# A change to a kernel

A Trainium2 kernel in raw Bass. Each change is traced through the code before it is run; then its result is given, and at the end why.

## The inputs

From the reference program:

~~~python
D_MODEL = 1024
BATCH = 1
SEQ = 1024
DEPTH = 2
DEC_BATCH = 8
DEC_SEQ = 16
PAST_LEN = 512
CHUNK = 64
QBLOCK = 128
EPS = 1e-6
NEG = -1e30
CONV_W = 256
CONV_K = 3
MLA_HEADS = 4
Q_LORA = 256
KV_LORA = 128
QK_NOPE = 128
QK_ROPE = 64
V_HEAD = 128
MLA_W = MLA_HEADS * V_HEAD
MLA_THETA = 10000.0
MLA_SCALE = (QK_NOPE + QK_ROPE) ** -0.5
SWA_HEADS = 4
SWA_KV_HEADS = 2
SWA_G = SWA_HEADS // SWA_KV_HEADS
SWA_HD = 64
SWA_W = SWA_HEADS * SWA_HD
WINDOW = 128
SWA_CACHE = WINDOW - CHUNK
SWA_THETA = 150000.0
D_MIX = CONV_W + MLA_W + SWA_W
IN_SIZES = (CONV_W, CONV_W, CONV_W, CONV_W,
            Q_LORA, KV_LORA, QK_ROPE, MLA_W,
            SWA_HEADS * SWA_HD, SWA_KV_HEADS * SWA_HD, SWA_KV_HEADS * SWA_HD, SWA_W)
D_IN = sum(IN_SIZES)
kernel_name = "hybrid_stream_conv_mla_swasink_step"
_drawn_inputs = setup_inputs
def setup_inputs(seed: int = 0) -> dict:
    key = jax.random.key(seed)
    ks = jax.random.split(key, 21)
    def nrm(k, shape, scale):
        return jax.random.normal(k, shape, jnp.float32) * scale
    return {
        "x_prompt": nrm(ks[0], (BATCH, SEQ, D_MODEL), 1.0),
        "x_sample": nrm(ks[1], (DEC_BATCH, DEC_SEQ, D_MODEL), 1.0),
        "c_prompt": nrm(ks[2], (BATCH, D_MODEL), 1.0),
        "c_sample": nrm(ks[3], (DEC_BATCH, D_MODEL), 1.0),
        "cache_conv": nrm(ks[4], (DEPTH, DEC_BATCH, CONV_K - 1, CONV_W), 1.0),
        "cache_mla_ckv": nrm(ks[5], (DEPTH, DEC_BATCH, PAST_LEN, KV_LORA), 1.0),
        "cache_mla_krope": nrm(ks[6], (DEPTH, DEC_BATCH, PAST_LEN, QK_ROPE), 1.0),
        "cache_swa_k": nrm(ks[7], (DEPTH, DEC_BATCH, SWA_CACHE, SWA_KV_HEADS, SWA_HD), 1.0),
        "cache_swa_v": nrm(ks[8], (DEPTH, DEC_BATCH, SWA_CACHE, SWA_KV_HEADS, SWA_HD), 1.0),
        "norm_g": 1.0 + nrm(ks[9], (DEPTH, D_MODEL), 0.05),
        "w_mod": nrm(ks[10], (DEPTH, D_MODEL, 3 * D_MODEL), D_MODEL ** -0.5),
        "b_mod": nrm(ks[11], (DEPTH, 3 * D_MODEL), 0.01),
        "w_in": nrm(ks[12], (DEPTH, D_MODEL, D_IN), D_MODEL ** -0.5),
        "conv_w": nrm(ks[13], (DEPTH, CONV_K, CONV_W), CONV_K ** -0.5),
        "q_norm_g": 1.0 + nrm(ks[14], (DEPTH, Q_LORA), 0.05),
        "kv_norm_g": 1.0 + nrm(ks[15], (DEPTH, KV_LORA), 0.05),
        "w_uq": nrm(ks[16], (DEPTH, Q_LORA, MLA_HEADS * (QK_NOPE + QK_ROPE)), Q_LORA ** -0.5),
        "w_ukv": nrm(ks[17], (DEPTH, KV_LORA, MLA_HEADS * (QK_NOPE + V_HEAD)), KV_LORA ** -0.5),
        "swa_sink": nrm(ks[18], (DEPTH, SWA_HEADS), 1.0),
        "w_out": nrm(ks[19], (DEPTH, D_MIX, D_MODEL), D_MIX ** -0.5),
        "final_norm_g": 1.0 + nrm(ks[20], (D_MODEL,), 0.05),
    }
def setup_inputs(seed=0):
    import zlib
    import numpy as np
    out = dict(_drawn_inputs(seed))
    spreads = {}
    factors = {'cache_mla_krope': 3.418, 'q_norm_g': 8.0, 'swa_sink': 8.0}
    for name, (base, spread) in spreads.items():
        noise = np.random.default_rng([zlib.crc32(name.encode()), seed]).standard_normal(out[name].shape)
        drawn = base * np.exp(spread * noise) if base else spread * noise
        out[name] = __import__('jax').numpy.asarray(drawn.astype(out[name].dtype))
    for name, factor in factors.items():
        out[name] = (out[name] * factor).astype(out[name].dtype)
    return out
~~~

## The kernel

This version passes the check below. Parts that the changes do not touch are left out, as marked.

~~~python
import numpy as np
import concourse.bass as bass
from concourse import mybir
F32 = mybir.dt.float32
F32R = mybir.dt.float32r
BF16 = mybir.dt.bfloat16
ACT = mybir.ActivationFunctionType
ALU = mybir.AluOpType
AX = mybir.AxisListType
P = 128
D = 1024
KD = D // P
DEPTH = 2
SEQ, NB, TS = 1024, 8, 16
NTOK = SEQ + NB * TS
TILES = NTOK // P
ST = TILES - 1
PAST = 512
BLK = 384
NBLK = NTOK // BLK
D_IN = 2752
EPS = 1e-6
NEG = -1e30
HEADS = 4
MLA_SCALE = (128 + 64) ** -0.5
SWA_SCALE = 64 ** -0.5
CH = 64
CONVW = 256
KV_KR, Q_LAT, SK_SV, S_Q, S_G, M_G0, M_G1, CV_H, CV_C, CV_B, CV_G = range(11)
PAIRS = [(1280, 192), (1024, 256), (2240, 256), (1984, 256), (2496, 256), (1472, 256), (1728, 256),
         (0, 256), (512, 256), (256, 256), (768, 256)]
NIN, NOUT = 2 * len(PAIRS), KD
ORDER_B = (6, 7, 2, 3, 4, 5, 0, 1)
NSUM = NIN + 2 * NOUT
# ... lines 35 to 41 stand in the diff
    loads = [("in", i) for i in range(2, len(PAIRS))] + [("uq", 0), ("ukv", 0)]
    loads += [("gate", i) for i in range(N_GATE)]
    loads += [] if last else [("next", i) for i in range(N_SHIFT_SCALE)]
# ... lines 45 to 58 left out
V_G, V_BMOD, V_QG, V_KVG, V_CONV, V_ROWS = 0, 8, 32, 34, 35, 41
# ... lines 60 to 67 left out
def plan_attention():
    groups, job, unit = [], 0, 0
    def add(kind, idx, jobs, keys):
        nonlocal job, unit
        units = len(keys)
        groups.append(dict(kind=kind, idx=idx, jobs=list(range(job, job + jobs)), keys=keys,
                           units=list(range(unit, unit + units))))
        job += jobs
        unit += units
    for kind, i in ORDER:
# ... lines 78 to 82 left out
GROUPS, NJOBS, NUNITS = plan_attention()
GROUP_OF = {j: g for g in GROUPS for j in g["jobs"]}
# ... lines 85 to 132 left out
    return done
TENSOR_STEPS = steps(TENSOR_ORDER, range(HEADS * NBLK), ())
SCALAR_STEPS = steps(SCALAR_ORDER, range(0, HEADS * NBLK, 2), [n for n in range(NUNITS) if COPIER[n] == 0])
# ... lines 136 to 142 stand in the diff
    def at(self, layer, k):
        return layer * self.per + k + self.first
class Lane:
    def __init__(self, eng, layer, own=None):
        self.eng, self.layer, self.own, self.count = eng, layer, own, {}
    def link(self, ins, sig=None):
        sig = sig or self.own
        ins.then_inc(sig.sem, 1)
        begun = sig.per - sig.first if self.layer == -1 else 0
        self.count[sig.name] = self.count.get(sig.name, begun) + 1
        self.eng.wait_ge(sig.sem, sig.at(self.layer, self.count[sig.name]))
def build(nc, io):
    H_AT, X_AT, G_AT, RAW_AT, SPL_AT, TAB_AT, ZT_AT, SM_AT = (
        0, 73728, 115200, 152064, 168448, 184832, 194048, 203424)
    base = -(-nc.sbuf_base // 32) * 32
    def at(name, off, shape, dt=F32):
        return nc.alloc_sbuf_tensor_at(name, shape, dt, offset=base + off)
# ... lines 160 to 164 left out
    cq = at("cq", X_AT, [P, 2, NTOK])
    ckvT = at("ckvT", X_AT + 9216, [P, NTOK])
# ... lines 167 to 172 left out
    mix = at("mix", G_AT, [P, KD, NTOK])
    sq_0 = at("sq_0", G_AT, [P, NBLK, KD, BLK])
    r_all = at("r_all", ZT_AT + 2048, [P, NTOK])
    raw = at("raw", RAW_AT, [P, 2, KD, 256])
    w_hi = [at(f"w_hi{s}", SPL_AT + 8192 * s, [P, KD, P], F32R) for s in range(2)]
    w_lo = [at(f"w_lo{s}", SPL_AT + 8192 * s + 4096, [P, KD, P], F32R) for s in range(2)]
    for s in range(4):
        w_hi.append(at(f"w_hi{2 + s}", G_AT + 8192 * s, [P, KD, P], F32R))
# ... lines 181 to 186 stand in the diff
    modrow = at("modrow", H_AT + 72704, [P, 256])
    cq_hi = at("cq_hi", X_AT + 23040, [P, 2, NTOK], F32R)
    cq_lo = at("cq_lo", X_AT, [P, 2, NTOK], F32R)
# ... lines 190 to 223 left out
    def sm(name, shape, dt=F32):
        size = int(np.prod(shape[1:])) * (2 if dt == BF16 else 4)
        t = at(name, small[0], shape, dt)
        small[0] += -(-size // 32) * 32
        return t
    ident = sm("ident", [P, P])
    ones = sm("ones", [P, 1])
    mhalf = sm("mhalf", [P, TILES])
    vec = sm("vec", [P, V_ROWS])
    convc = sm("convc", [P, 2, 2 * NB])
    mod = sm("mod", [P, 3, KD, 1 + NB])
    amul = sm("amul", [P, KD, 1 + NB])
    cT = sm("cT", [P, KD, 32])
    pick = sm("pick", [P, 1 + NB])
    sink = sm("sink", [P, 2, HEADS])
    nsink = sm("nsink", [P, 2, HEADS])
    state = sm("state", [P, 2, 2 + 2 * NB])
    edge = sm("edge", [P, 2 * CH], BF16)
    mean = sm("mean", [P, TILES])
# ... lines 243 to 248 stand in the diff
    esink = sm("esink", [P, SLOTS, HEADS])
    psum_p = sm("psum_p", [P, SLOTS, HEADS])
    rinv = sm("rinv", [P, SLOTS, HEADS])
    fin_g = sm("fin_g", [P, KD])
    o_rows = sm("o_rows", [P, P])
    assert base + small[0] <= nc.sbuf_usable_end, (base + small[0], nc.sbuf_usable_end)
    ckv_hi = at("ckv_hi", TAB_AT, [P, NTOK], F32R)
    ckv_lo = at("ckv_lo", TAB_AT + 4608, [P, NTOK], F32R)
# ... lines 257 to 262 left out
    psum = nc.alloc_psum_tensor("psum", [P, 8, 512], F32)
    modw = [[at(f"modw{half}{i}", H_AT + 18432 * half + 36864 * i, [P, 4, 2, 512]) for i in range(2)] for half in range(2)]
    x_kept = nc.dram_tensor("x_scratch", (P, KD, NTOK), F32).ap()
    def sg(name, per=0, first=0):
        return Signal(nc, name, per, first)
# ... lines 268 to 281 left out
    lat_acc = sg("latent_squares_added", 1)
# ... lines 283 to 299 left out
    z_done = sg("chunk_summed", NSUM, 1)
    z_act = sg("chunk_read_by_scalar", len(ACT_CHUNKS))
# ... lines 302 to 312 stand in the diff
    turn_T = sg("latents_turned", 3)
    turn_c = sg("latents_copied", 3)
# ... lines 315 to 318 left out
    q_hi = sg("queries_hi_ready", ST - SPLIT_FROM)
    q_lo = sg("queries_lo_ready", ST - SPLIT_FROM)
# ... lines 321 to 332 left out
    negmax = sg("negmax_ready", NJOBS)
# ... lines 334 to 386 left out
    def b3(t):
        return t.rearrange("p (n t) -> p n t", t=BLK)
    def blk(n):
        return slice(n * BLK, (n + 1) * BLK)
    def spread(ap, n):
        return ap.unsqueeze(2).broadcast_to([ap.shape[0], ap.shape[1], n])
    def tile(t):
        return slice(t * P, (t + 1) * P)
# ... lines 395 to 419 left out
    def s_view(j):
        b = banks_of(j)
        return psum[:, b[0]:b[-1] + 1, :].rearrange("p a b -> p (a b)")[:, 0:job_width(j)]
# ... lines 423 to 427 left out
    def p_view(j):
        return probs(j)[:, 0:job_width(j)]
# ... lines 430 to 441 left out
    with nc.Block() as block:
        @block.sync
        def _(sp):
            sp.dma_start(ident[:], io["c_ident"]).then_inc(s_const.sem, 16)
            sp.dma_start(craw[:], io["cT"]).then_inc(s_c.sem, 16)
            sp.dma_start(x[:, :, blk(0)], io["xT"][:, :, blk(0)]).then_inc(s_x[0].sem, 16)
# ... lines 448 to 456 left out
            for n in range(1, NBLK):
                sp.dma_start(x[:, :, blk(n)], io["xT"][:, :, blk(n)]).then_inc(s_x[n].sem, 16)
# ... lines 459 to 468 left out
            def layer(L, last):
                lane = Lane(sp, L)
                loads, plan, _ = plans[last]
                def free(x):
                    kind, i = x
                    if kind in ("in", "out", "again"):
                        sp.wait_ge(lo_w.sem, lo_w.at(lane.layer, 2 * i + {"in": 0, "out": NIN, "again": NIN + NOUT}[kind]))
# ... lines 476 to 483 left out
                def load(x):
                    kind, i = x
# ... lines 486 to 502 left out
                    else:
                        cols = slice(256 * i, 256 * i + 256)
# ... lines 505 to 524 left out
                for x_ in loads[:len(PAIRS) - 2]:
# ... lines 526 to 528 left out
                    elif x_ == ("in", CV_H):
                        sp.wait_ge(svt_c.sem, svt_c.at(lane.layer, 3))
# ... lines 531 to 535 left out
                for i in range(2):
                    sp.dma_start(sv_s[i][0:CH], io["cache_swa_v"][L, i]).then_inc(sws_in.sem, 16)
                    for j in range(4):
                        b = 4 * i + j
                        sp.dma_start(sv_s[i][CH:OWN_KEYS, j, :], sv[TS * b:TS * b + TS, ST, :]).then_inc(sws_in.sem, 16)
                sp.wait_ge(score_p.sem, score_p.at(lane.layer, 6))
# ... lines 542 to 548 stand in the diff
                sp.dma_start(io["swa_v"][L], sv[:, ST - 1:TILES, :]).then_inc(outs.sem, 16)
                sp.wait_ge(z_dve.sem, z_dve.at(lane.layer, 2 * CV_B + 1))
                sp.dma_start(io["conv_stateT"][L], state[:]).then_inc(outs.sem, 16)
                sp.wait_ge(pv_p.sem, pv_p.at(lane.layer, TILES))
# ... lines 553 to 555 left out
                place = {step: n for n, step in enumerate(TENSOR_STEPS)}
# ... lines 557 to 571 left out
                sp.wait_ge(uv_mm.sem, uv_mm.at(lane.layer, TILES - 1))
# ... lines 573 to 581 left out
                for k in range(KD):
                    sp.wait_ge(z_dve.sem, z_dve.at(lane.layer, NIN + k + 1))
# ... lines 584 to 586 left out
                for j, k in enumerate(ORDER_B):
                    sp.wait_ge(z_dve.sem, z_dve.at(lane.layer, NIN + NOUT + j + 1))
# ... lines 589 to 606 left out
        def _(pool):
            pool.memset(ones[:], 1.0).then_inc(s_cst.sem, 1)
# ... lines 609 to 623 left out
            def rstd_b(lane, final=False):
# ... lines 625 to 627 left out
                pool.tensor_tensor(rstd[:, TILES_A:TILES], mean[:, TILES_A:TILES], mhalf[:, TILES_A:TILES], ALU.pow)\
                    .then_inc(rstd_x.sem, 1)
            def layer(L, last):
# ... lines 631 to 637 stand in the diff
                    pool.tensor_tensor(rstdl[:, i, :], meanl[:, i, :], mhalf[:], ALU.pow).then_inc(lat_rstd.sem, 1)
                add_squares(lane, sq_a, 0)
                rstd_a(lane)
                add_squares(lane, sq_b, KD)
            def first_root(n):
                pool.wait_ge(s_mean.sem, n + 1)
                ts = slice(3 * n, 3 * n + 3)
                pool.tensor_tensor(rstd[:, ts], mean[:, ts], mhalf[:, ts], ALU.pow).then_inc(s_rstd.sem, 1)
# ... lines 646 to 661 left out
        def _(pe):
# ... lines 663 to 733 left out
            def layer(L, last):
# ... lines 735 to 751 left out
                def chunk(c, s):
                    pe.wait_ge(lo_w.sem, lo_w.at(lane.layer, c - 1))
                    pe.wait_ge(z_dve.sem, z_dve.at(lane.layer, c - 1))
# ... lines 755 to 766 left out
                def layer_0_in():
                    def quarter(n, q):
                        pe.wait_ge(lo_h.sem, FIRST.index((n, q)) + 1)
# ... lines 770 to 796 left out
                def first_in():
# ... lines 798 to 812 left out
                    pe.wait_ge(z_dve.sem, z_dve.at(lane.layer, 0))
# ... lines 814 to 818 left out
                def first_out():
                    pe.wait_ge(z_dve.sem, z_dve.at(lane.layer, NIN))
# ... lines 821 to 830 left out
                def out_a(k):
                    pe.wait_ge(lo_w.sem, lo_w.at(lane.layer, NIN + k - 1))
                    pe.wait_ge(z_dve.sem, z_dve.at(lane.layer, NIN + k - 1))
                    s = k % 2
                    products(w_slot(NIN + k), [(n, 3 * s + n) for n in range(2)], range(KD)).then_inc(z_done.sem, 1)
                def out_b(j, spread=False):
# ... lines 837 to 842 left out
                    if j >= 2:
                        pe.wait_ge(z_dve.sem, z_dve.at(lane.layer, NIN + NOUT + j - 1))
# ... lines 845 to 853 left out
                if L == 0:
                    layer_0_in()
# ... lines 856 to 872 stand in the diff
                    else:
                        pe.wait_ge(z_dve.sem, z_dve.at(lane.layer, 2 * SK_SV + 2))
# ... lines 875 to 894 stand in the diff
                    pe.wait_ge(z_dve.sem, z_dve.at(lane.layer, c - 1))
                    for n in range(NBLK):
                        mm = products(s, [(n, 3 * s + n)], range(KD))
# ... lines 898 to 915 stand in the diff
                        for b in range(NB):
                            i, strip = b // 4, slice(32 * (b % 4), 32 * (b % 4) + 32)
                            for kv, half in enumerate(HALVES):
# ... lines 919 to 921 left out
                    for i in range(2 if t < ST else 0):
# ... lines 923 to 962 left out
                def turned(n):
                    if n == 1:
                        pe.wait_ge(gated_p.sem, gated_p.at(lane.layer, TILES))
# ... lines 966 to 978 left out
                for c in range(2 * SPLIT_AFTER + 2, NIN - 1):
                    t, s = c - LOCAL_FROM, c % 2
                    pe.wait_ge(lo_w.sem, lo_w.at(lane.layer, c - 1))
                    pe.wait_ge(z_dve.sem, z_dve.at(lane.layer, c - 1))
# ... lines 983 to 989 left out
                pe.wait_ge(z_dve.sem, z_dve.at(lane.layer, NIN - 2))
# ... lines 991 to 1006 left out
                def q_rope(m):
                    n, j = divmod(m, 2)
                    if m == 0:
                        pe.wait_ge(up_lo.sem, up_lo.at(lane.layer, 1))
                        pe.wait_ge(z_dve.sem, z_dve.at(lane.layer, NIN - 1))
                    elif m == 3:
                        pe.wait_ge(z_dve.sem, z_dve.at(lane.layer, NIN))
# ... lines 1014 to 1121 left out
                def turn_back(i):
                    pe.wait_ge(own_out.sem, own_out.at(lane.layer, i + 1))
                    pe.transpose(psum[:, 6, P:2 * P], o_rows[:], ident[:]).then_inc(own_T.sem, 1)
# ... lines 1125 to 1170 left out
                for k in range(2, NOUT):
                    if k == 5:
                        pe.wait_ge(uv_ok.sem, uv_ok.at(lane.layer, TILES))
# ... lines 1174 to 1185 left out
        def _(act):
            act.wait_ge(s_c.sem, 16)
            act.activation(csil[:], craw[:], ACT.Tanh, scale=0.5).then_inc(s_cs.sem, 1)
            for n in range(NBLK):
                act.wait_ge(s_x[n].sem, 16)
                for ks in (slice(0, 4), slice(4, 8)):
                    act.activation(sq_0[:, n, ks], x[:, ks, blk(n)], ACT.Square).then_inc(s_sq.sem, 1)
            act.wait_ge(s_cT.sem, 1)
            def first_roots(n):
                act.wait_ge(s_bc.sem, n + 1)
                act.activation(r_all[:, blk(n)], psum[:, 3 + n, 0:BLK], ACT.Copy).then_inc(s_rc.sem, 1)
# ... lines 1197 to 1206 left out
            def first_modulate(lane, n, q):
                cols = slice(n * BLK, min(n * BLK + BLK, SEQ))
# ... lines 1209 to 1211 left out
                for k in (2 * q, 2 * q + 1) if n == NBLK - 1 else (2 * q + 1,):
                    ins = act.activation(x[:, k, cols], x[:, k, cols], ACT.Identity, bias=mod[:, 0, k, 0:1],
                                         scale=amul[:, k, 0:1])
                lane.link(ins)
                act.wait_ge(s_h.sem, FIRST.index((n, q)) + 1)
                lane.link(act.activation(h_hi[:, ks, blk(n)], x[:, ks, blk(n)], ACT.Copy), hi_h)
            def modulate(lane, n, half):
                cols = slice(n * BLK, min(n * BLK + BLK, SEQ))
                ks = slice(4 * half, 4 * half + 4)
                scaled_wait(lane, n, half)
                for k in range(4 * half, 4 * half + 4):
                    ins = act.activation(scaled[:, k, cols], scaled[:, k, cols], ACT.Identity, bias=mod[:, 0, k, 0:1],
                                         scale=amul[:, k, 0:1])
# ... lines 1225 to 1239 left out
            def layer(L, last):
# ... lines 1241 to 1243 left out
                def split_w(c, load=None):
                    (s, count), src, view = w_views(c, last, load)
                    act.wait_ge(w_in[s].sem, w_in[s].at(lane.layer, count))
                    lane.link(act.activation(view(w_hi[w_slot(c)]), src, ACT.Copy), hi_w)
                def rotate(src, pick, sig):
                    for i, (a, b) in enumerate(QUADS):
                        ins = act.activation(pick(rot[a:a + 32, :]), src[b:b + 32], ACT.Copy)
                        lane.link(ins, sig if i == 3 else None)
                def chunk(c):
                    pair, j = divmod(c, 2)
# ... lines 1254 to 1260 stand in the diff
                            act.wait_ge(x_out_a.sem, x_out_a.at(lane.layer, 0))
                            act.wait_ge(x_out_b.sem, x_out_b.at(lane.layer, 0))
                        act.wait_ge(lo_h.sem, lo_h.at(lane.layer, 2))
                        for a, half in enumerate(HALVES):
                            lane.link(act.activation(b3(krT[half]), z[HALVES[1 - a]], ACT.Copy), z_act if a else None)
                        act.wait_ge(z_dve.sem, z_dve.at(lane.layer, c + 1))
                        rotate(krT, lambda r: r, kr_rot)
                    elif (pair, j) in ((SK_SV, 0), (S_Q, 0), (S_Q, 1)):
                        n = {(SK_SV, 0): 1, (S_Q, 0): 2, (S_Q, 1): 3}[(pair, j)]
                        act.wait_ge(roped.sem, roped.at(lane.layer, n))
                        rotate(z, b3, z_act)
# ... lines 1272 to 1278 stand in the diff
                        dst = (rot, svT)[j]
                        lane.link(act.activation(b3(dst[:]), z, ACT.Tanh, scale=0.5), z_act)
# ... lines 1281 to 1294 left out
                def local_exps(t):
# ... lines 1296 to 1299 left out
                    for h in range(HEADS):
                        w = P if t < ST else OWN_KEYS
                        act.activation(probs_p[t % 2][:, h, 0:w], local_s[:, h // 2, P * (h % 2):P * (h % 2) + w], ACT.Exp,
                                       bias=nmax[:, s, h:h + 1], scale=SWA_SCALE, accum_out=psum_p[:, s, h:h + 1])
                    lane.link(act.activation(esink[:, s, :], esink[:, s, :], ACT.Exp), expd_p)
                for c in range(NIN):
# ... lines 1306 to 1309 left out
                    if c in ACT_CHUNKS:
                        chunk(c)
                    if 0 <= t <= ST:
                        local_copy(t)
                    if 0 <= t + 1 <= ST:
# ... lines 1315 to 1327 stand in the diff
                        lane.link(act.activation(w_uqr_hi[:], w_uqr[:], ACT.Copy), up_hi)
                        act.wait_ge(pv_p.sem, pv_p.at(lane.layer, TILES))
                        for n in range(3):
                            act.wait_ge(turn_T.sem, turn_T.at(lane.layer, n + 1))
                            w = 4 if n < 2 else 1
                            lane.link(act.activation(ckv[:, 4 * n:4 * n + w, :],
                                                     psum[:, 7 - n % 2, 0:P * w].rearrange("p (t c) -> p t c", c=P), ACT.Copy),
# ... lines 1335 to 1339 left out
                act.wait_ge(z_dve.sem, z_dve.at(lane.layer, NIN))
                def turn_query(m):
                    act.wait_ge(qr_mm.sem, qr_mm.at(lane.layer, m + 1))
                    act.wait_ge(roped.sem, roped.at(lane.layer, max(4, m + 2)))
                    rotate(psum[:, rope_bank(m), 0:BLK], lambda r: r[:, blk(m % 3)], qr_rot)
                def latent_query(m):
                    n, h = divmod(m, HEADS)
                    act.wait_ge(qa_mm.sem, qa_mm.at(lane.layer, m + 1))
                    lane.link(act.activation(qa[:, h, blk(n)], psum[:, latent_bank(m), 0:BLK], ACT.Copy), qa_c)
                def exps(j):
                    s = slot_of(j)
# ... lines 1351 to 1357 stand in the diff
                        act.wait_ge(pv.sem, pv.at(lane.layer, g["units"][-1] + 1))
                        at_ = P_ORDER.index(g["idx"])
                        if at_ >= 2:
                            act.wait_ge(uv_mm.sem, uv_mm.at(lane.layer, at_ - 1))
                        lane.link(act.activation(oL[:, at_ % 2], psum[:, 6, :].rearrange("p (h t) -> p h t", h=HEADS),
                                                 ACT.Copy), ol_c)
                    else:
                        act.wait_ge(own_T.sem, own_T.at(lane.layer, g["idx"] + 1))
                        cols = slice(2 * TS * g["idx"], 2 * TS * (g["idx"] + 1))
# ... lines 1367 to 1381 left out
                def split_q(t):
                    if t - 2 >= SPLIT_FROM:
                        act.wait_ge(score.sem, score.at(lane.layer, GROUPS[INDEX["p", t - 2]]["jobs"][-1] + 1))
                    elif t % 2 == 1:
                        act.wait_ge(pv_p.sem, pv_p.at(lane.layer, TILES))
# ... lines 1387 to 1399 left out
                def out_half(i):
                    n, half = OUT_HALVES[i]
                    if i == 0:
                        act.wait_ge(score.sem, score.at(lane.layer, NJOBS))
                        act.wait_ge(pt_T.sem, pt_T.at(lane.layer, GROUPS[INDEX["p", ST - 2]]["units"][-1] + 1))
# ... lines 1405 to 1408 left out
                    act.wait_ge(uv_ok.sem, uv_ok.at(lane.layer, (3, 6, TILES)[n]))
# ... lines 1410 to 1445 left out
                for k in range(NOUT):
                    act.wait_ge(z_dve.sem, z_dve.at(lane.layer, NIN + k + 1))
# ... lines 1448 to 1450 left out
                def squares_b(*js):
                    for j in js:
                        act.wait_ge(z_dve.sem, z_dve.at(lane.layer, NIN + NOUT + j + 1))
# ... lines 1454 to 1492 left out
        def _(dve):
            dve.wait_ge(s_const.sem, 16)
            dve.tensor_tensor(pick[:], ident[:, 0:1 + NB], ident[:, 32:33 + NB], ALU.add).then_inc(s_pick.sem, 1)
# ... lines 1496 to 1500 left out
            dve.scalar_tensor_tensor(csil[:], csil[:], 1.0, craw[:], ALU.add, ALU.mult).then_inc(s_cs.sem, 1)
# ... lines 1502 to 1560 left out
            def first_add(n):
                dve.wait_ge(s_sq.sem, 2 * n + 2)
                before.link(dve.tensor_tensor(sq_0[:, n, 0:4], sq_0[:, n, 0:4], sq_0[:, n, 4:8], ALU.add))
                dve.tensor_tensor(sq_0[:, n, 0:2], sq_0[:, n, 0:2], sq_0[:, n, 2:4], ALU.add).then_inc(s_add.sem, 1)
            def first_mean(n):
                dve.wait_ge(s_sum.sem, n + 1)
                ts = slice(3 * n, 3 * n + 3)
                dve.tensor_scalar(mean[:, ts], psum[:, n, 0:3], 1.0 / D, EPS, ALU.mult, ALU.add).then_inc(s_mean.sem, 1)
# ... lines 1569 to 1576 left out
            def first_modulate(n, q):
                first_scaled(dve, n, q)
                cols = slice(n * BLK, min(n * BLK + BLK, SEQ))
# ... lines 1580 to 1588 left out
            def first_lo(n, q):
                ks = slice(2 * q, 2 * q + 2)
                dve.wait_ge(hi_h.sem, FIRST.index((n, q)) + 1)
# ... lines 1592 to 1638 left out
            dve.sem_inc(z_dve.sem, 1)
            def layer(L, last):
# ... lines 1641 to 1643 left out
                tt = lambda *a, sig=None: lane.link(dve.tensor_tensor(*a), sig)
                stt = lambda *a, sig=None: lane.link(dve.scalar_tensor_tensor(*a), sig)
                ts = lambda *a, sig=None: lane.link(dve.tensor_scalar(*a), sig)
                cp = lambda *a, sig=None: lane.link(dve.tensor_copy(*a), sig)
# ... lines 1648 to 1682 left out
                def local_gate(t):
                    dve.wait_ge(pv_p.sem, pv_p.at(lane.layer, t + 1))
                    dve.wait_ge(score_p.sem, score_p.at(lane.layer, min(t + 2, TILES)))
# ... lines 1686 to 1689 left out
                for c in range(NIN):
# ... lines 1691 to 1695 left out
                    pair, j = divmod(c, 2)
                    z = zset(c)
                    if c == NIN - 1:
                        dve.wait_ge(up_hi.sem, up_hi.at(lane.layer, 1))
                        tt(cq_lo[:], cq[:], cq_hi[:].bitcast(F32), ALU.subtract)
                        tt(w_uqr_lo[:], w_uqr[:], w_uqr_hi[:].bitcast(F32), ALU.subtract, sig=up_lo)
                    dve.wait_ge(z_done.sem, z_done.at(lane.layer, c + 1))
# ... lines 1703 to 1709 stand in the diff
                        cp(b3(svT[:]), z, sig=z_dve)
                    elif pair in (KV_KR, SK_SV, S_Q):
                        dve.wait_ge(tab_in.sem, tab_in.at(lane.layer, 0 if pair == KV_KR else 16))
                        out = {KV_KR: krT[:], SK_SV: skT[:], S_Q: sqT[:, j, :]}[pair]
                        if pair == KV_KR:
                            tt(b3(out), z, b3(out), ALU.add, sig=z_dve)
                            dve.wait_ge(kr_rot.sem, kr_rot.at(lane.layer, 1))
                            tt(out, out, tab[:, 0, :], ALU.mult)
                        else:
                            tt(b3(out), z, b3(tab[:, 0, :]), ALU.mult, sig=z_dve)
                        tt(rot[:], rot[:], tab[:, 1, :], ALU.mult)
                        tt(out, out, rot[:], ALU.add, sig=roped)
                    elif pair in (S_G, M_G0, M_G1):
# ... lines 1723 to 1729 stand in the diff
                        y = mix[:, j, :]
                        if j == 0:
                            dve.wait_ge(svt_T.sem, svt_T.at(lane.layer, 3))
                        lane.link(dve.memset(up[:, 0:2], 0.0))
                        cp(us[:, :, 0:2], convc[:, j, :].rearrange("p (b t) -> p b t", t=2))
                        tt(up[:, 2:2 + 2 * BLK].rearrange("p (n t) -> p n t", t=BLK), z[:, 0:2, :],
                           y[:, 0:2 * BLK].rearrange("p (n t) -> p n t", t=BLK), ALU.mult)
                        tt(up[:, 2 + 2 * BLK:2 + SEQ], z[:, 2, 0:SEQ - 2 * BLK], y[:, 2 * BLK:SEQ], ALU.mult)
# ... lines 1738 to 1748 left out
                    elif pair == CV_B:
                        tt(b3(mix[:, j, :]), z, b3(mix[:, j, :]), ALU.mult, sig=z_dve)
                    else:
                        r = (rot, svT)[j]
                        stt(b3(r[:]), b3(r[:]), 1.0, z, ALU.add, ALU.mult, sig=z_dve)
                        if j:
                            for k in range(2):
                                dve.wait_ge(mq_h.sem, mq_h.at(lane.layer, k + 1))
                                tt(mq_lo[:, k], psum[:, 6 + k, :].rearrange("p (h c) -> p h c", h=HEADS),
# ... lines 1758 to 1778 stand in the diff
                    if 0 <= t + 1 <= ST:
                        local_maxima(t + 1)
                        local_normalise(t + 1)
                dve.wait_ge(tab_in.sem, tab_in.at(lane.layer, 32))
                def rope_query(m):
                    n, j = divmod(m, 2)
                    dve.wait_ge(qr_rot.sem, qr_rot.at(lane.layer, m + 1))
                    rope(qr[:, j, blk(n)], psum[:, rope_bank(m), 0:BLK], tab[:, 0, blk(n)], tab[:, 1, blk(n)], rot[:, blk(m % 3)],
# ... lines 1787 to 1791 left out
                def sample_queries():
                    for s, half in enumerate(HALVES):
                        for a in range(2):
                            ins = dve.tensor_copy(
# ... lines 1796 to 1799 left out
                    for a in range(2):
                        cp(qas[:, :, 32 * a:32 * a + 32].rearrange("p b (j t) -> p b j t", j=2),
                           qa[:].rearrange("p (j a) t -> p a j t", a=2)[:, a, :, SEQ:NTOK]
                           .rearrange("p j (b t) -> p b j t", t=TS), sig=qas_ok)
                def maxima(j):
                    s = slot_of(j)
                    dve.wait_ge(score.sem, score.at(lane.layer, j + 1))
                    if GROUP_OF[j]["kind"] == "mla_p":
# ... lines 1808 to 1814 stand in the diff
                    g = GROUP_OF[j]
                    if g["kind"] == "mla_s":
                        if g["idx"]:
                            dve.wait_ge(own_out.sem, own_out.at(lane.layer, g["idx"]))
# ... lines 1819 to 1891 left out
                dve.wait_ge(uv_mm.sem, uv_mm.at(lane.layer, TILES))
# ... lines 1893 to 2042 left out
~~~

## The check

Each version is built for the chip and then run in the instruction-level simulator with its race detector on. The run must end, and the outputs must be finite and agree with the reference within bounds. A version can fail by a data race, a semaphore race, a deadlock, NaN or inf, wrong values, a read of memory that it has not written, or a refusal by the build. The simulator fills memory that was never written with NaN and refuses most reads of bytes that still belong to an earlier tile.

## Change 1, to the kernel above

~~~diff
--- before.py
+++ after.py
@@ -35,7 +35,8 @@
 NSPLIT = NIN + NOUT + 2
 TILES_A = 6
 COLS_A = TILES_A * P
-ACT_CHUNKS = [c for c in range(NIN) if c // 2 in (KV_KR, Q_LAT, S_Q, S_G, M_G0, M_G1, CV_G) or c == 2 * SK_SV]
+ACT_CHUNKS = [c for c in range(NIN) if c // 2 in (KV_KR, Q_LAT, S_Q, S_G, M_G0, M_G1, CV_G) and c or c == 2 * SK_SV]
+Q_SQUARED = ACT_CHUNKS.index(2 * Q_LAT + 1) + 1
 SPLIT_AFTER = S_G + 1
 N_SHIFT_SCALE, N_GATE = 8, 4
 def plan_loads(last):
@@ -136,7 +137,7 @@
 VECTOR_STEPS = steps(VECTOR_ORDER, range(1, HEADS * NBLK, 2), [n for n in range(NUNITS) if COPIER[n] == 1])
 N_STORES = 5
 Y_ENDS = 8
-DVE_STEPS, ACT_STEPS = 222, 56
+DVE_STEPS, ACT_STEPS = 224, 58
 class Signal:
     def __init__(self, nc, name, per, first=0):
         self.sem, self.per, self.name, self.first = nc.alloc_semaphore(name), per, name, first
@@ -181,6 +182,8 @@
         w_lo.append(at(f"w_lo{2 + s}", G_AT + 8192 * s + 4096, [P, KD, P], F32R))
     sq_a = [at(f"sq_a{i}", ZT_AT + 3072 * i, [P, COLS_A]) for i in range(3)]
     sq_b = [at(f"sq_b{i}", a, [P, BLK]) for i, a in enumerate((G_AT + 32768, G_AT + 34304, X_AT + 38400))]
+    lat_t = at("lat_t", G_AT, [P, TILES, P])
+    lat_junk = at("lat_junk", G_AT + 4 * 4 * NTOK, [P, TILES, P])
     tmp_s = at("tmp_s", G_AT + 35840, [P, P])
     w_uqr = at("w_uqr", RAW_AT + 8192, [P, 2, 2 * P])
     modrow0 = at("modrow0", H_AT + 34816, [P, 2, 256])
@@ -243,6 +246,7 @@
     rstd = sm("rstd", [P, TILES])
     meanl = sm("meanl", [P, 2, TILES])
     rstdl = sm("rstdl", [P, 2, TILES])
+    q_scale = sm("q_scale", [P, 2, TILES])
     qrs = sm("qrs", [P, PAIRS_S, 64])
     smax = sm("smax", [P, SLOTS, HEADS])
     nmax = sm("nmax", [P, SLOTS, HEADS])
@@ -302,11 +306,18 @@
     z_dve = sg("chunk_read_by_vector", NSUM, 1)
     roped = sg("rope_done", 4 + 2 * NBLK)
     kr_rot = sg("key_rope_rotated", 1)
-    lat_sum = sg("latents_summed", 1)
+    raw_T = sg("raw_latents_turned", 3)
+    raw_c = sg("raw_latents_copied", 3)
+    lat_sq = sg("latent_squares_summed", 1)
+    qsq_T = sg("query_squares_turned", 3)
+    qsq_r = sg("query_squares_summed", 3)
     lat_mean = sg("latent_means_ready", 2)
     lat_rstd = sg("latent_rstds_ready", 2)
-    lat_bc = sg("latent_rstds_spread", 2 * NBLK)
-    lat_ok = sg("latents_normed", 2 * NBLK)
+    lat_n = sg("turned_latents_normed", 1)
+    lat_T = sg("latents_turned_back", 3)
+    lat_c = sg("latents_normed", 3)
+    q_bc = sg("sample_query_rstds_spread", 1)
+    q_ok = sg("sample_queries_normed", 1)
     svt_T = sg("swa_values_turned", 3)
     svt_c = sg("swa_values_copied", 3)
     w_uv_in = sg("w_uv_landed", 16)
@@ -542,7 +553,7 @@
                 sp.dma_start(sk_s[:], io["cache_swa_kT"][L]).then_inc(sws_in.sem, 16)
                 load(("uq", 0))
                 load(("ukv", 0))
-                sp.wait_ge(lat_ok.sem, lat_ok.at(lane.layer, 2 * NBLK))
+                sp.wait_ge(lat_c.sem, lat_c.at(lane.layer, 3))
                 sp.dma_start(io["mla_ckvT"][L], ckvT[:]).then_inc(outs.sem, 16)
                 sp.dma_start(io["mla_kropeT"][L], krT[0:64, :]).then_inc(outs.sem, 16)
                 sp.dma_start(io["swa_kT"][L], skT[:, SEQ - CH:NTOK]).then_inc(outs.sem, 16)
@@ -631,7 +642,7 @@
                 lane = Lane(pool, L)
                 if L:
                     rstd_b(lane)
-                pool.wait_ge(z_act.sem, z_act.at(lane.layer, 2 * Q_LAT + 2))
+                pool.wait_ge(z_act.sem, z_act.at(lane.layer, Q_SQUARED))
                 pool.tensor_tensor(mix[:, 1, :], mix[:, 1, :], mix[:, 5, :], ALU.add).then_inc(lat_acc.sem, 1)
                 for i in range(2):
                     pool.wait_ge(lat_mean.sem, lat_mean.at(lane.layer, i + 1))
@@ -856,17 +867,40 @@
                 else:
                     first_in()
                 chunks(2, 2 * SPLIT_AFTER)
-                def latent_sums(i):
-                    if i == 0:
-                        pe.wait_ge(z_act.sem, z_act.at(lane.layer, 2 * Q_LAT + 2))
+                def raw_turn(n):
+                    if n:
+                        pe.wait_ge(raw_c.sem, raw_c.at(lane.layer, n))
+                    else:
                         pe.wait_ge(lo_h.sem, lo_h.at(lane.layer, 2))
+                    for i in range(4 if n < 2 else 1):
+                        mm = pe.transpose(psum[:, 6, tile(i)], ckvT[:, tile(4 * n + i)], ident[:])
+                    mm.then_inc(raw_T.sem, 1)
+                def squares_turn(n):
+                    if n == 2:
+                        pe.wait_ge(lat_acc.sem, lat_acc.at(lane.layer, 1))
+                    elif n == 0:
+                        pe.wait_ge(raw_c.sem, raw_c.at(lane.layer, 3))
+                        pe.wait_ge(qsq_r.sem, qsq_r.at(lane.layer, 1))
                     else:
-                        pe.wait_ge(lat_acc.sem, lat_acc.at(lane.layer, 1))
-                    for t in range(TILES):
-                        mm = pe.matmul(psum[:, 6, 16 * i + t:16 * i + t + 1], mix[:, i, tile(t)], ones[:],
-                                       start=True, stop=True)
-                    if i:
-                        mm.then_inc(lat_sum.sem, 1)
+                        pe.wait_ge(svt_c.sem, svt_c.at(lane.layer, 3))
+                    for i in range(4) if n < 2 else (1,):
+                        mm = pe.transpose(psum[:, 6 + n % 2, tile(i)], mix[:, 1, tile(4 * n + i if n < 2 else ST)], ident[:])
+                    mm.then_inc(qsq_T.sem, 1)
+                def turn_latents(n):
+                    if n == 0:
+                        pe.wait_ge(lat_n.sem, lat_n.at(lane.layer, 1))
+                    if n < 2:
+                        pe.wait_ge(qsq_r.sem, qsq_r.at(lane.layer, n + 2))
+                    else:
+                        pe.wait_ge(lat_c.sem, lat_c.at(lane.layer, 1))
+                    for i in range(4 if n < 2 else 1):
+                        mm = pe.transpose(psum[:, 6 + n % 2, tile(i)], lat_t[:, 4 * n + i, :], ident[:])
+                    mm.then_inc(lat_T.sem, 1)
+                def sample_query_spread():
+                    pe.wait_ge(lat_rstd.sem, lat_rstd.at(lane.layer, 2))
+                    pe.wait_ge(lat_c.sem, lat_c.at(lane.layer, 2))
+                    pe.matmul(psum[:, 7, 0:P], rstdl[:, 1, ST:TILES].broadcast_to([P, P]), ident[:], start=True, stop=True)\
+                        .then_inc(q_bc.sem, 1)
                 def turn_values(n):
                     if n:
                         pe.wait_ge(svt_c.sem, svt_c.at(lane.layer, n))
@@ -875,20 +909,6 @@
                     for i in range(4 if n < 2 else 1):
                         mm = pe.transpose(psum[:, 7, tile(i)], svT[:, tile(4 * n + i)], ident[:])
                     mm.then_inc(svt_T.sem, 1)
-                def latent_spread(m):
-                    i, n = divmod(m, NBLK)
-                    pe.wait_ge(lat_rstd.sem, lat_rstd.at(lane.layer, i + 1))
-                    if m == 0:
-                        pe.wait_ge(lat_mean.sem, lat_mean.at(lane.layer, 2))
-                    elif m == 1:
-                        pe.wait_ge(svt_c.sem, svt_c.at(lane.layer, 3))
-                    else:
-                        pe.wait_ge(lat_ok.sem, lat_ok.at(lane.layer, m - 1))
-                    for t in range(3):
-                        mm = pe.matmul(psum[:, 6 + m % 2, tile(t)],
-                                       rstdl[:, i, 3 * n + t:3 * n + t + 1].broadcast_to([P, P]), ident[:],
-                                       start=True, stop=True)
-                    mm.then_inc(lat_bc.sem, 1)
                 for c in (2 * SPLIT_AFTER, 2 * SPLIT_AFTER + 1):
                     s = c % 2
                     pe.wait_ge(lo_w.sem, lo_w.at(lane.layer, c - 1))
@@ -898,18 +918,26 @@
                         if n == NBLK - 1:
                             mm.then_inc(z_done.sem, 1)
                         if s == 0:
-                            if n < 2:
-                                latent_sums(n)
+                            raw_turn(n)
+                            if n == 2:
+                                squares_turn(2)
                             turn_values(n)
+                        elif n == 0:
+                            squares_turn(0)
+                            squares_turn(1)
+                        elif n == 1:
+                            turn_latents(0)
+                            turn_latents(1)
                         else:
-                            latent_spread(2 * n)
-                            latent_spread(2 * n + 1)
+                            turn_latents(2)
+                            sample_query_spread()
                 def local_scores(t):
                     if t:
                         pe.wait_ge(expd_p.sem, expd_p.at(lane.layer, t))
                     else:
                         pe.wait_ge(roped.sem, roped.at(lane.layer, 4))
-                        pe.wait_ge(lat_ok.sem, lat_ok.at(lane.layer, 2 * NBLK))
+                        pe.wait_ge(lat_c.sem, lat_c.at(lane.layer, 3))
+                        pe.wait_ge(q_ok.sem, q_ok.at(lane.layer, 1))
                     if t == ST:
                         pe.wait_ge(sws_in.sem, sws_in.at(lane.layer, 16 * (3 + NB)))
                         pe.wait_ge(own_k.sem, own_k.at(lane.layer, 1))
@@ -1254,7 +1282,7 @@
                     z = zset(c)
                     act.wait_ge(z_done.sem, z_done.at(lane.layer, c + 1))
                     if pair in (KV_KR, Q_LAT) and (pair, j) != (KV_KR, 1):
-                        k = {0: 0, 2: 1, 3: 5}[c]
+                        k = {2: 1, 3: 5}[c]
                         lane.link(act.activation(b3(mix[:, k, :]), z, ACT.Square), z_act)
                     elif (pair, j) == (KV_KR, 1):
                         if L:
@@ -1272,7 +1300,7 @@
                     elif pair in (S_G, M_G0, M_G1):
                         k = {S_G: 6, M_G0: 2, M_G1: 4}[pair] + j
                         if pair == M_G1:
-                            act.wait_ge(lat_sum.sem, lat_sum.at(lane.layer, 1))
+                            act.wait_ge(lat_acc.sem, lat_acc.at(lane.layer, 1))
                         lane.link(act.activation(b3(mix[:, k, :]), z, ACT.Tanh, scale=0.5), z_act)
                     elif pair == CV_G:
                         act.wait_ge(z_dve.sem, z_dve.at(lane.layer, 2 * CV_B + 2))
@@ -1315,13 +1343,27 @@
                         local_exps(t + 1)
                     if c == 2 * SPLIT_AFTER - 1:
                         for n in range(3):
+                            w = 4 if n < 2 else 1
+                            act.wait_ge(raw_T.sem, raw_T.at(lane.layer, n + 1))
+                            lane.link(act.activation(lat_t[:, 4 * n:4 * n + w, :],
+                                                     psum[:, 6, 0:P * w].rearrange("p (t c) -> p t c", c=P), ACT.Copy),
+                                      raw_c)
                             act.wait_ge(svt_T.sem, svt_T.at(lane.layer, n + 1))
-                            w = 4 if n < 2 else 1
                             lane.link(act.activation(sv[:, 4 * n:4 * n + w, :],
                                                      psum[:, 7, 0:P * w].rearrange("p (t c) -> p t c", c=P), ACT.Copy),
                                       svt_c)
+                            for t in range(4 * n, 4 * n + w):
+                                ins = act.activation(lat_junk[:, t, :], lat_t[:, t, :], ACT.Square,
+                                                     accum_out=meanl[:, 0, t:t + 1])
+                            lane.link(ins, lat_sq if n == 2 else None)
+                    if c == 2 * SPLIT_AFTER:
+                        for n in range(3):
+                            act.wait_ge(lat_T.sem, lat_T.at(lane.layer, n + 1))
+                            cols = slice(4 * P * n, min(4 * P * (n + 1), NTOK))
+                            lane.link(act.activation(ckvT[:, cols], psum[:, 6 + n % 2, 0:cols.stop - cols.start], ACT.Copy,
+                                                     scale=vec[:, V_KVG:V_KVG + 1]), lat_c)
                     if c == NIN - 2:
-                        act.wait_ge(lat_ok.sem, lat_ok.at(lane.layer, 2 * NBLK))
+                        act.wait_ge(q_ok.sem, q_ok.at(lane.layer, 1))
                         lane.link(act.activation(cq_hi[:], cq[:], ACT.Copy))
                         s_uq, count = plans[last][1][("uq", 0)]
                         act.wait_ge(w_in[s_uq].sem, w_in[s_uq].at(lane.layer, count))
@@ -1351,7 +1393,9 @@
                     act.wait_ge(negmax.sem, negmax.at(lane.layer, j + 1))
                     if SLOT_FREE[j] is not None:
                         act.wait_ge(pt_T.sem, pt_T.at(lane.layer, SLOT_FREE[j] + 1))
-                    lane.link(act.activation(p_view(j), s_view(j), ACT.Exp, bias=nmax[:, s, 0:1], scale=MLA_SCALE,
+                    g = GROUP_OF[j]
+                    scale = q_scale[:, 0, g["idx"]:g["idx"] + 1] if g["kind"] == "mla_p" else MLA_SCALE
+                    lane.link(act.activation(p_view(j), s_view(j), ACT.Exp, bias=nmax[:, s, 0:1], scale=scale,
                                              accum_out=psum_p[:, s, 0:1]), expd)
                 def out(g):
                     if g["kind"] == "mla_p":
@@ -1703,7 +1747,7 @@
                     if c in ACT_CHUNKS:
                         dve.wait_ge(z_act.sem, z_act.at(lane.layer, ACT_CHUNKS.index(c) + 1))
                     if pair == KV_KR and j == 0:
-                        ts(b3(ckvT[:]), z, vec[:, V_KVG:V_KVG + 1], None, ALU.mult, sig=z_dve)
+                        cp(b3(ckvT[:]), z, sig=z_dve)
                     elif pair == Q_LAT:
                         ts(b3(cq[:, j, :]), z, vec[:, V_QG + j:V_QG + j + 1], None, ALU.mult, sig=z_dve)
                     elif pair == SK_SV and j == 1:
@@ -1723,7 +1767,7 @@
                         k = {S_G: 6, M_G0: 2, M_G1: 4}[pair] + j
                         stt(b3(mix[:, k, :]), b3(mix[:, k, :]), 1.0, z, ALU.add, ALU.mult, sig=z_dve)
                     elif pair == CV_H:
-                        dve.wait_ge(lat_sum.sem, lat_sum.at(lane.layer, 1))
+                        dve.wait_ge(lat_T.sem, lat_T.at(lane.layer, 3))
                         cp(b3(mix[:, j, :]), z, sig=z_dve)
                     elif pair == CV_C:
                         up, us = u[:, j, 0:2 + SEQ], u[:, j, 2 + SEQ:].rearrange("p (b t) -> p b t", t=TS + 2)
@@ -1758,21 +1802,25 @@
                                    mq_hi[:, k].bitcast(F32), ALU.subtract, sig=mq_l)
                         stt(mix[:, j, :], r[:], 0.5, mix[:, j, :], ALU.mult, ALU.mult, sig=conv_ok if j else None)
                     if c == 2 * SPLIT_AFTER - 1:
-                        dve.wait_ge(lat_sum.sem, lat_sum.at(lane.layer, 1))
-                        for i, width in enumerate((128, 256)):
-                            ts(meanl[:, i, :], psum[:, 6, 16 * i:16 * i + TILES], 1.0 / width, EPS, ALU.mult, ALU.add,
-                               sig=lat_mean)
+                        dve.wait_ge(lat_sq.sem, lat_sq.at(lane.layer, 1))
+                        ts(meanl[:, 0, :], meanl[:, 0, :], 1.0 / 128, EPS, ALU.mult, ALU.add, sig=lat_mean)
                     if c == 2 * SPLIT_AFTER:
-                        for i in range(2):
-                            for n in range(NBLK):
-                                m = NBLK * i + n
-                                dve.wait_ge(lat_bc.sem, lat_bc.at(lane.layer, m + 1))
-                                r = psum[:, 6 + m % 2, 0:BLK]
-                                if i == 0:
-                                    tt(ckvT[:, blk(n)], ckvT[:, blk(n)], r, ALU.mult, sig=lat_ok)
-                                else:
-                                    tt(cq[:, :, blk(n)], cq[:, :, blk(n)], r.unsqueeze(1).broadcast_to([P, 2, BLK]),
-                                       ALU.mult, sig=lat_ok)
+                        for i, n in enumerate((2, 0, 1)):
+                            dve.wait_ge(qsq_T.sem, qsq_T.at(lane.layer, i + 1))
+                            a, w = (P, 1) if n == 2 else (0, 4)
+                            lane.link(dve.tensor_reduce(meanl[:, 1, 4 * n:4 * n + w],
+                                                        psum[:, 6 + n % 2, a:a + P * w].rearrange("p (t c) -> p t c", c=P),
+                                                        AX.X, ALU.add), qsq_r)
+                            if n == 2:
+                                dve.wait_ge(lat_rstd.sem, lat_rstd.at(lane.layer, 1))
+                                tt(lat_t[:], lat_t[:], spread(rstdl[:, 0, :], P), ALU.mult, sig=lat_n)
+                        ts(meanl[:, 1, :], meanl[:, 1, :], 1.0 / 256, EPS, ALU.mult, ALU.add, sig=lat_mean)
+                        dve.wait_ge(lat_rstd.sem, lat_rstd.at(lane.layer, 2))
+                        for a, sign in enumerate((1, -1)):
+                            ts(q_scale[:, a, :], rstdl[:, 1, :], sign * MLA_SCALE, None, ALU.mult)
+                        dve.wait_ge(q_bc.sem, q_bc.at(lane.layer, 1))
+                        tt(cq[:, :, SEQ:NTOK], cq[:, :, SEQ:NTOK], psum[:, 7, 0:P].unsqueeze(1).broadcast_to([P, 2, P]),
+                           ALU.mult, sig=q_ok)
                     t = c - LOCAL_FROM
                     if 0 <= t <= ST:
                         local_gate(t)
@@ -1808,7 +1856,9 @@
                         w = job_width(j)
                         lane.link(dve.memset(s_view(j)[0:CH, w - CH:w], NEG))
                     lane.link(dve.tensor_reduce(smax[:, s, 0:1], s_view(j), AX.X, ALU.max))
-                    ts(nmax[:, s, 0:1], smax[:, s, 0:1], -MLA_SCALE, None, ALU.mult, sig=negmax)
+                    g = GROUP_OF[j]
+                    scale = q_scale[:, 1, g["idx"]:g["idx"] + 1] if g["kind"] == "mla_p" else -MLA_SCALE
+                    ts(nmax[:, s, 0:1], smax[:, s, 0:1], scale, None, ALU.mult, sig=negmax)
                 def normalise(j):
                     s = slot_of(j)
                     dve.wait_ge(expd.sem, expd.at(lane.layer, j + 1))
~~~

### Trace

1. The diff in order.
   - `ACT_CHUNKS` loses chunk 0, and `Q_SQUARED` is new.
   - `DVE_STEPS` goes 222 to 224, and `ACT_STEPS` 56 to 58.
   - `lat_t` lies at G_AT, over `mix[:,0]`. `lat_junk` lies at G_AT+18432, over `mix[:,4]`.
   - `q_scale` is new, [P,2,9].
   - The latent signals are replaced.
   - SP waits on `lat_c`, and the Pool wait on `z_act` is renumbered.
   - PE gets `raw_turn`, `squares_turn`, `turn_latents` and `sample_query_spread` on banks 6 and 7. `latent_sums` and `latent_spread` go.
   - ACT drops the chunk 0 square, M_G1 waits on `lat_acc`, and there are new blocks at c=9 and c=10.
   - MLA prompt exps and maxima take a per-query scale.
   - DVE copies raw `ckvT`, CV_H waits on `lat_T`, and the c=9 and c=10 blocks are new.

2. Chunk numbering. SPLIT_AFTER is 5, so the split chunks are 10 and 11. `A and c or c == 4` parses as (A and c) or c==4, giving [1,2,3,4,6,...,13,20,21]. Q_SQUARED is index(3)+1 = 3. By the third `z_act`, chunks 1, 2 and 3 are read, so `mix[:,1]` and `mix[:,5]` hold squares before Pool adds them. The key 0 dropped from `{2: 1, 3: 5}` is never used now.

3. Step constants. DVE own-lane links added: the two `q_scale` lines, each `ts` without `sig`, so 222+2 = 224. ACT own-lane links added: the squares for n=0 and n=1 (n=2 goes to `lat_sq`), so 56+2 = 58. Per-layer counts: raw_T, raw_c, qsq_T, qsq_r, lat_T and lat_c 3 each; lat_mean and lat_rstd 2; lat_sq, lat_n, q_bc and q_ok 1. All agree.

4. Does dropping the ACT read of chunk 0 free its banks too early? DVE alone reads that `z` now and increments `z_dve`, on which PE waits. It closes.

5. Aliases. `lat_t` is 9*128*4 = 4608 bytes, exactly `mix[:,0]`. The next writer is CV_H j=0, after `dve.wait_ge(lat_T.sem, lat_T.at(lane.layer, 3))`, so the PE reads are over. `mix[:,1]` is rewritten at chunk 15, after DVE has seen all three `qsq_T`. `lat_junk` covers `mix[:,4]`, next written by ACT itself at chunk 12 after linked squares. `mix[:,5]` is read by Pool, and M_G1 waits on `lat_acc`. Earlier `w_hi`/`w_lo` contents there were already overwritten in part by `mix[:,5]` at chunk 3 (slot s=2 ends at 24576, `mix[:,5]` starts at 23040).

6. Does the exchange deadlock? PE at c=10 runs raw_turn(0), values(0), raw_turn(1) after raw_c 1, values(1) after svt_c 1, and so on. ACT at c=9 runs in the same alternation. `lat_sq` follows the third trip, DVE gives lat_mean 1, Pool gives lat_rstd 1, and DVE finishes chunk 10, takes qsq_T 1 and gives qsq_r 1 and lat_n. At c=11, n=0, PE needs raw_c 3, qsq_r 1 and svt_c 3; at n=1 lat_n, qsq_r 2 and 3; at n=2 lat_c 1, then lat_rstd 2 and lat_c 2. ACT enters its c=10 block after `chunk(10)`, which DVE needs for chunk 10. No cycle shows. The weight-split position is left out, but ACT already waited on PE of chunk c+1 at c=9, and DVE at c=10.

7. Arithmetic. The squares precede the gain, so 1/256 and 1/128 are right. Queries are linear in `cq`, so a positive per-row factor may move into the score scale; row p of tile idx matches `rstdl[:,1,idx]`. `nmax` uses the same factor negated. Sample columns 1024:1152 of `cq` are scaled explicitly and keep MLA_SCALE. `ckvT` gets `scale=vec[:, V_KVG:V_KVG + 1]` on latent partitions after the turn back. An ACT scale and a DVE scalar of shape [P,1] in fp32 are legal.

8. Consumers of the new `ckvT`. SP waits on `lat_c` 3. PE waits on `lat_c` 3 and `q_ok` in `local_scores(0)`. ACT wrote it and linked. DVE readers are left out, but anything after a `pv_p` wait inherits PE's `lat_c` 3.

9. Bank 7. Values n=2 is read by ACT before svt_c 3, squares_turn(1) waits for it, turn_latents(1) waits for qsq_r 3, and sample_query_spread waits for lat_c 2. Each user waits for the previous reader.

10. Bank 6, trip by trip. raw_turn(1) waits for raw_c 1, raw_turn(2) for raw_c 2. squares_turn(0) waits for raw_c 3 and qsq_r 1. turn_latents(0) waits for qsq_r 2, turn_latents(2) for lat_c 1. `squares_turn(2)` remains.

11. Is squares_turn(2) ordered against the ACT read of raw_turn(2)? raw_turn(2) writes `psum[:, 6, 0:128]` and raises raw_T to 3. ACT, waiting on raw_T 3, then reads `psum[:, 6, 0:P * w]` with w=1 for raw_c 3. The next PE call is `squares_turn(2)`, whose only wait is `lat_acc` 1, reached from chunk 3 squares long before. It transposes into `psum[:, 6, tile(1)]`, columns 128 to 255 of the same bank on all 128 partitions. No wait on raw_c 3 stands between. The bytes are disjoint, but the Trainium skill's PSUM page states that a TensorE write and a ScalarE read of one bank and quadrant at once collide even at disjoint columns, and asks for guarding by bank.

12. Can they meet in time? PE's n=2 products lie between raw_c 2 and raw_turn(2), during which ACT finishes svt_c 2 and four 128-wide squares, so ACT may well be idle at raw_T 3 when PE goes straight on to the next transpose. Also, DVE's first `tensor_reduce` reads bank 6 columns 128:256 on qsq_T 1. It follows lat_sq through the c=9 block, and lat_sq follows raw_c 3 in ACT order, so that DVE read is ordered. Only the PE write against the ACT read is open.

13. Weighing. Counts, aliases, arithmetic and waits elsewhere close. The open pair is the bank 6 transpose beside the unfinished ACT copy, unordered on every schedule at bank granularity. If ordering were judged by bytes alone, columns 0:128 and 128:256 would not clash and the version would pass. The forecast is a PSUM bank conflict, with real room for a pass.

Verdict before the run: it fails with a data race (chance of passing: 42 in 100).

### Result

The version failed with a data race.

~~~text
PsumBankConflict: PSUM bank conflict (core 0): Activation READ(psum) and the earlier PE WRITE(psum) both use PSUM bank 6, partitions 0-31, and nothing orders them: the earlier instruction is PE instruction #881 and engine Activation is only synchronized with PE instructions through #880.
Prior Instruction I-1107 :  PE Matmult wait:S[latent_squares_added]>=1 out=[dt.float32@psum_set+3200:[[4096, 128], [1, 128]]] in=[dt.float32@ident_129_set:[[128, 128], [1, 128]], dt.float32@mix_63_set+2176:[[9216, 128], [1, 128]]] start_tensor_calc=True stop_tensor_calc=True is_transpose=True tile_size=(128, 128) tile_position=(0, 0)  update:S[query_squares_turned]++1
Current Instruction I-7077 : ACT Activation wait:S[raw_latents_turned]>=3 out=[dt.float32@lat_t_85_set+1024:[[1152, 128], [1, 128]]] in=[dt.float32@psum_set+3072:[[4096, 128], [1, 128]], 0, 1, 0] func=ActivationFunctionType.Copy  update:S[raw_latents_copied]++1
~~~

## Trying a fix

Step 11 found it: I-1107 is `squares_turn(2)`, PE #881, writing bank 6 at 3200; I-7077 is the `raw_c` 3 copy reading at 3072, synchronized only through #880, `raw_turn(2)`. The transpose must wait for `raw_c` 3; `squares_turn(0)` already waits, too late.

~~~diff
--- before.py
+++ after.py
@@ -879,4 +879,5 @@
                     if n == 2:
                         pe.wait_ge(lat_acc.sem, lat_acc.at(lane.layer, 1))
+                        pe.wait_ge(raw_c.sem, raw_c.at(lane.layer, 3))
                     elif n == 0:
                         pe.wait_ge(raw_c.sem, raw_c.at(lane.layer, 3))
~~~

The transpose now follows the ACT copy. No cycle arises: `raw_c` 3 needs `raw_T` 3 and `svt_T` 2, both raised by PE before this wait. Counts and space stay as they were. The other printed users of banks 6 and 7 wait for their readers. What remains is a fault in left-out lines, or in values, that the early stop hid. Chance of passing: 83 in 100.

The patched version passed the check.

The run bears out that the wait closes the bank 6 conflict without a deadlock; the patched version was not run on a chip. The patch cures the fault and gives up the overlap of that transpose with the ACT copy; the `raw_c` 3 wait in `squares_turn(0)` is now spare. "The other printed users of banks 6 and 7 wait for their readers" outruns the print: for example, `raw_turn(0)` waits for `lo_h` 2, whose tie to earlier readers lies in left-out lines.

## Why change 1 failed

The deciding rule, applied by the check and stated by the Trainium skill's PSUM page, is that accesses by two engines to one bank and quadrant need an order even at disjoint columns. Before the change `latent_sums` filled bank 6 and raised `lat_sum` after its last matmul, while the value copies that ACT made in its block at c=9 read bank 7. The PSUM page measured the collision error and wrong read data; the failing version was not run on a chip.

The trace in hindsight. The forecast was right, and step 11 decided it.

One false step, 12: "PE's n=2 products lie between raw_c 2 and raw_turn(2)". They follow `turn_values(1)`, which waits for `svt_c` 1; the wait for `raw_c` 2 stands inside `raw_turn(2)`, after the products. ACT being idle was therefore a guess. Step 1 is loose: `lat_acc`, `lat_mean` and `lat_rstd` are kept, and ACT's block at c=9 and DVE's blocks at c=9 and c=10 are changed rather than new.

Steps 6 and 8 rested partly on left-out lines, the weight splits and DVE readers of `ckvT`. The failing run settles step 13's open doubt: order between two engines' accesses to PSUM is judged by bank and partitions, not by bytes. The patched version keeps the step constants and aliases that steps 3 and 5 closed, and it passed.

To carry over. When a change puts another PE write into a PSUM bank and quadrant that another engine has been signalled to access, check that the signal comes after that write, that the write waits for the access to end, or that the access also waits for that write, whatever the columns.
